# A change to a kernel

A Trainium2 kernel in Tile. Each change is traced through the code before it is run; then its result is given, and at the end why.

## The inputs

From the reference program:

~~~python
D_MODEL = 1024
BATCH = 1
SEQ = 1024
DEPTH = 1
GRID_W = 64
CTX_LEN = 256
D_MIX = D_MODEL
D_SGU = D_MIX // 2
SGU_HEADS = 4
SGU_HEAD_DIM = D_SGU // SGU_HEADS
CHUNK = 128
D_LRU = D_MIX - D_SGU
LRU_HEADS = 8
LRU_HEAD_DIM = D_LRU // LRU_HEADS
CONV_W = 4
CONV_PAD = (1, 2)
RG_C = 8.0
N_EXPERTS = 16
EC_FACTOR = 2
D_EXPERT = 2048
N_MOD = 6
D_IN = 2 * D_SGU + 2 * D_LRU
EPS = 1e-6
kernel_name = "hybrid_sgu_rglru_ecmoe_dit"
_drawn_inputs = setup_inputs
def setup_inputs(seed: int = 0) -> dict:
    key = jax.random.key(seed)
    ks = jax.random.split(key, 32)
    f32 = jnp.float32
    def nrm(k, shape, scale):
        return jax.random.normal(k, shape, f32) * scale
    a0 = jax.random.uniform(ks[20], (DEPTH, 2, D_LRU), f32, 0.9, 0.999)
    p = a0 ** (1.0 / RG_C)
    rg_lam = jnp.log(p) - jnp.log1p(-p)
    return {
        "x": nrm(ks[0], (BATCH, SEQ, D_MODEL), 1.0),
        "c": nrm(ks[1], (BATCH, D_MODEL), 1.0),
        "ctx": nrm(ks[2], (BATCH, CTX_LEN, D_MODEL), 1.0),
        "c_ctx": nrm(ks[3], (D_MODEL,), 1.0),
        "w_mod": nrm(ks[4], (DEPTH, D_MODEL, N_MOD * D_MODEL), 0.5 * D_MODEL ** -0.5),
        "b_mod": nrm(ks[5], (DEPTH, N_MOD * D_MODEL), 0.02),
        "norm1_g": 1.0 + nrm(ks[6], (DEPTH, D_MODEL), 0.02),
        "norm2_g": 1.0 + nrm(ks[7], (DEPTH, D_MODEL), 0.02),
        "w_in": nrm(ks[8], (DEPTH, D_MODEL, D_IN), D_MODEL ** -0.5),
        "sgu_g": 1.0 + nrm(ks[9], (DEPTH, D_SGU), 0.02),
        "sgu_w": nrm(ks[10], (DEPTH, SGU_HEADS, CHUNK, CHUNK), CHUNK ** -0.5),
        "sgu_b": 1.0 + nrm(ks[11], (DEPTH, SGU_HEADS, CHUNK), 0.02),
        "conv_w": nrm(ks[12], (DEPTH, CONV_W, D_LRU), CONV_W ** -0.5),
        "conv_b": nrm(ks[13], (DEPTH, D_LRU), 0.02),
        "rg_wa": nrm(ks[14], (DEPTH, 2, LRU_HEADS, LRU_HEAD_DIM, LRU_HEAD_DIM), LRU_HEAD_DIM ** -0.5),
        "rg_ba": nrm(ks[15], (DEPTH, 2, D_LRU), 0.02),
        "rg_wi": nrm(ks[16], (DEPTH, 2, LRU_HEADS, LRU_HEAD_DIM, LRU_HEAD_DIM), LRU_HEAD_DIM ** -0.5),
        "rg_bi": nrm(ks[17], (DEPTH, 2, D_LRU), 0.02),
        "rg_lam": rg_lam,
        "w_out": nrm(ks[18], (DEPTH, D_MIX, D_MODEL), D_MIX ** -0.5),
        "w_router": nrm(ks[19], (DEPTH, D_MODEL, N_EXPERTS), D_MODEL ** -0.5),
        "w1": nrm(ks[21], (DEPTH, N_EXPERTS, D_MODEL, D_EXPERT), D_MODEL ** -0.5),
        "w3": nrm(ks[22], (DEPTH, N_EXPERTS, D_MODEL, D_EXPERT), D_MODEL ** -0.5),
        "w2": nrm(ks[23], (DEPTH, N_EXPERTS, D_EXPERT, D_MODEL), D_EXPERT ** -0.5),
        "final_g": 1.0 + nrm(ks[24], (D_MODEL,), 0.02),
    }
def setup_inputs(seed=0):
    import zlib
    import numpy as np
    out = dict(_drawn_inputs(seed))
    spreads = {}
    factors = {'norm1_g': 4.958,
     'norm2_g': 8.0,
     'sgu_g': 8.0,
     'sgu_b': 8.0,
     'rg_ba': 8.0,
     'rg_bi': 8.0,
     'final_g': 2.839}
    for name, (base, spread) in spreads.items():
        noise = np.random.default_rng([zlib.crc32(name.encode()), seed]).standard_normal(out[name].shape)
        drawn = base * np.exp(spread * noise) if base else spread * noise
        out[name] = __import__('jax').numpy.asarray(drawn.astype(out[name].dtype))
    for name, factor in factors.items():
        out[name] = (out[name] * factor).astype(out[name].dtype)
    return out
~~~

## The kernel

This version passes the check below. Parts that the changes do not touch are left out, as marked.

~~~python
from contextlib import ExitStack
import concourse.bass as bass
import concourse.tile as tile
from concourse import mybir
from concourse._compat import with_exitstack
F32 = mybir.dt.float32
F32R = mybir.dt.float32r
BF = mybir.dt.bfloat16
I32 = mybir.dt.int32
AF = mybir.ActivationFunctionType
OP = mybir.AluOpType
AX = mybir.AxisListType
S = 1024
D = 1024
CTX = 256
NE = 16
FE = 2048
P = 128
CAP = 128
EPS = 1e-6
RAW = 12
LA = 2
class Two:
    def __init__(self, tiles, n):
        self.tiles, self.n = tiles, n
    def __getitem__(self, ix):
        i = ix[1]
        if isinstance(i, slice):
            h = i.start // self.n
            assert (i.stop - 1) // self.n == h
            i = slice(i.start - h * self.n, i.stop - h * self.n)
        else:
            h, i = divmod(i, self.n)
        return self.tiles[h][(ix[0], i) + tuple(ix[2:])]
@with_exitstack
def hybrid_layer(ctx, tc, x, c, ctxt, c_ctx, w_mod, b_mod, norm1_g, norm2_g, w_in, sgu_g, sgu_w,
# ... lines 37 to 39 left out
    V, A, PE, G = nc.vector, nc.scalar, nc.tensor, nc.gpsimd
    x = x[0]
    ctxt = ctxt[0]
    out = out[0]
    w_mod, w_in, w_out, w_router = w_mod[0], w_in[0], w_out[0], w_router[0]
    w1, w3, w2 = w1[0], w3[0], w2[0]
    con = ctx.enter_context(tc.tile_pool(name="con", bufs=1))
    rawp = ctx.enter_context(tc.tile_pool(name="raw", bufs=RAW))
    psp = ctx.enter_context(tc.tile_pool(name="ps", bufs=8, space=bass.MemoryType.PSUM))
    drp = ctx.enter_context(tc.tile_pool(name="dr", bufs=1, space=bass.MemoryType.DRAM))
    ctx.enter_context(tc.manual_schedule())
    x2d = drp.tile([S, D], F32, name="x2d")
    hx2d = drp.tile([S, D], F32, name="hx2d")
    def bank(shape, name):
        return psp.tile(shape, F32, name=name, tag="bk")
    def raw(shape, dt, name):
        return rawp.tile(shape, dt, name=name, tag="raw")
    def raw2(shape, dt, name):
        n = shape[1] // 2
        return Two([raw([shape[0], n] + shape[2:], dt, name) for _ in range(2)], n)
    units, ready, pieces = [], {}, []
    nsplit, nused = [0], [0]
    def load_next(n=1, queue=nc.sync):
        for _ in range(n):
            which, w, e, u = pieces.pop(0)
            q, h = divmod(u, 2)
            r = 4096 // w.shape[2]
            t = raw([P, 2048], F32, "raw")
            src = w[e, q * P * r:(q + 1) * P * r, :].rearrange("(p k) f -> p (k f)", p=P)
            queue.dma_start(t, src[:, h * 2048:(h + 1) * 2048])
            units.append(((which, e, u), t))
    def plan(which, w, e):
        pieces.extend((which, w, e, u) for u in range(8))
    def load(which, w, e):
        plan(which, w, e)
        while pieces:
            load_next()
    def presplit(n, eng, pool=None):
        while nsplit[0] < min(len(units), n):
            s = units[nsplit[0]][1]
            hi = (pool or sp).tile([P, 2048], F32R, name="hi")
            lo = (pool or sp).tile([P, 2048], F32R, name="lo")
            A.activation(hi, s, AF.Copy)
            eng.tensor_tensor(lo, s, hi, op=OP.subtract)
            ready[nsplit[0]] = (hi, lo)
            nsplit[0] += 1
    def unit(key):
        n = nused[0]
        nused[0] += 1
        assert units[n][0] == key
        presplit(max(n + 1 + LA, min(n + 3 + LA, 8)), V)
        return ready.pop(n)
    plan("1", w1, 0)
    plan("3", w3, 0)
    ph1 = ExitStack()
    wbs, bps, p0s = ExitStack(), ExitStack(), ExitStack()
    wb = wbs.enter_context(tc.tile_pool(name="wb", bufs=2, side="right"))
    bp = bps.enter_context(tc.tile_pool(name="bp", bufs=1, side="right"))
    p0 = p0s.enter_context(tc.tile_pool(name="p0", bufs=1, side="right"))
    prm = p0.tile([72, P], F32, name="prm")
    prm2 = p0.tile([56, P], F32, name="prm2")
# ... lines 101 to 106 left out
    def wblk(n):
        if n // 2 not in wraw:
            t = wb.tile([P, 8, 2 * P], F32, name="wraw")
            col = wcols[n // 2]
            nc.sync.dma_start(t, w_in[:, col:col + 2 * P].rearrange("(k p) f -> p k f", p=P))
            wraw[n // 2] = t
        return wraw[n // 2][:, :, (n % 2) * P:(n % 2 + 1) * P]
    wm0 = {}
    ctx_sb = p0.tile([P, 2, D], F32, name="ctx_sb")
# ... lines 116 to 126 left out
    jp = con.tile([P, P], I32, name="jp")
    G.iota(jp, pattern=[[1, P]], base=0, channel_multiplier=-1)
    ident = con.tile([P, P], F32, name="ident")
    V.tensor_scalar(ident, jp, 0.0, None, op0=OP.is_equal)
    iota_s = con.tile([P, P], F32, name="iota_s")
    G.iota(iota_s, pattern=[[1, P]], base=0, channel_multiplier=0,
           allow_small_or_imprecise_dtypes=True)
    tv = con.tile([P, 8, NE, 2], F32, name="tv")
# ... lines 135 to 144 left out
    ones = con.tile([P, 2], F32, name="ones")
    V.memset(ones, 1.0)
    pos = con.tile([P, 8, NE], F32, name="pos")
    epst = con.tile([P, 1], F32, name="epst")
    V.memset(epst, EPS)
    stat = con.tile([P, 3, 10], F32, name="stat")
    prmT = con.tile([P, P], F32, name="prmT")
    cc = p0.tile([P, 16], F32, name="cc")
    pp = bank([P, P], "pp")
    PE.transpose(pp[:, :16], prm[:16], ident[:16, :16])
    V.tensor_copy(cc, pp[:, :16])
    def rstd(dst, ssq, m, n, gap=lambda: None):
        V.tensor_scalar(m, ssq, 1.0 / n, EPS, op0=OP.mult, op1=OP.add)
        A.activation(dst, m, AF.Ln)
        A.activation(dst, dst, AF.Exp, scale=-0.5)
        gap()
        V.tensor_mul(m, m, dst)
        gap()
        V.tensor_mul(m, m, dst)
        gap()
        V.tensor_scalar(m, m, -0.5, 1.5, op0=OP.mult, op1=OP.add)
        gap()
        V.tensor_mul(dst, dst, m)
    cs = con.tile([P, 8, 2], F32, name="cs")
    sc = p0.tile([P, 16], F32, name="sc")
    A.activation(sc, cc, AF.Exp, scale=-1.0)
    V.tensor_scalar(sc, sc, 1.0, None, op0=OP.add)
# ... lines 172 to 174 left out
    cs4 = p0.tile([P, 8, 4], F32R, name="cs4")
    V.tensor_copy(cs4[:, :, 0:2], cs)
    V.tensor_sub(cs4[:, :, 2:4], cs, cs4[:, :, 0:2])
    mrow = p0.tile([4, 2048], F32, name="mrow")
    junk = p0.tile([P, D], F32, name="junk")
    def row_sq(v, o):
        A.activation(junk, v, AF.Square, accum_out=stat[:, 0, o:o + 1])
    def row_ln(o, n):
        G.tensor_scalar(stat[:, 1, o:o + n], stat[:, 0, o:o + n], 1.0 / D, EPS, op0=OP.mult, op1=OP.add)
        A.activation(stat[:, 2, o:o + n], stat[:, 1, o:o + n], AF.Ln)
        A.activation(stat[:, 2, o:o + n], stat[:, 2, o:o + n], AF.Exp, scale=-0.5)
    def row_nr(o, n):
        m, r = stat[:, 1, o:o + n], stat[:, 2, o:o + n]
        G.tensor_tensor(m, m, r, op=OP.mult)
        G.tensor_tensor(m, m, r, op=OP.mult)
        G.tensor_scalar(m, m, -0.5, 1.5, op0=OP.mult, op1=OP.add)
        G.tensor_tensor(r, r, m, op=OP.mult)
    def row_nrm(v, o):
        V.tensor_scalar(v, v, stat[:, 2, o:o + 1], None, op0=OP.mult)
    lam = prmT[:, 72:80]
    lt = p0.tile([P, 4, 8], F32, name="lt")
    c8 = con.tile([P, 2, 8], F32, name="c8")
# ... lines 197 to 214 left out
    def wsplit(n, eng=V):
        t = wblk(n)
        hi = wb.tile([P, 8, P], F32R, name="wh")
        lo = wb.tile([P, 8, P], F32R, name="wl")
        A.activation(hi, t, AF.Copy)
        eng.tensor_tensor(lo, t, hi, op=OP.subtract)
        return hi, lo
    pm = [bank([4, 512], "pm") for _ in range(4)]
    ctr = []
    def ctx_t(kp):
        p = bank([P, 2, CTX], "tp")
        for j in range(2):
            k = 2 * kp + j
            for t in range(2):
                PE.transpose(p[:, j, t * P:(t + 1) * P], ctx_sb[:, t, k * P:(k + 1) * P], ident)
        ctr.append(p)
    for k in range(8):
        hi = p0.tile([P, 2048], F32R, name="mhi", bufs=2)
        lo = p0.tile([P, 2048], F32R, name="mlo", bufs=2)
        for c0, n_ in (((0, 4),) if k < 7 else ((0, 1), (1, 1), (2, 1), (3, 1))):
            sl = slice(c0 * 512, (c0 + n_) * 512)
            A.activation(hi[:, sl], wm0[k][:, sl], AF.Copy)
# ... lines 237 to 255 left out
    for n in range(4):
        (A.copy if n % 2 else V.tensor_copy)(mrow[:, n * 512:(n + 1) * 512], pm[n])
    w_ = [wsplit(0), wsplit(1, G)]
    pt = bank([P, 16, 4], "pmt")
    for j in range(16):
        PE.transpose(pt[:, j], mrow[:, j * P:(j + 1) * P], ident[:4, :4])
    ctx_t(3)
    modc = con.tile([P, 16, 2], F32, name="modc")
    V.tensor_tensor(modc, pt[:, :, 0:2], prmT[:, 16:32].unsqueeze(2).to_broadcast([P, 16, 2]), op=OP.add)
    V.tensor_tensor(modc, pt[:, :, 2:4], modc, op=OP.add)
    A1 = con.tile([P, 8, 2], F32, name="A1")
    V.scalar_tensor_tensor(A1, modc[:, 8:16, :], 1.0,
# ... lines 268 to 274 left out
    NR = 6
    ring0 = p0.tile([P, NR, 512], F32, name="mt")
    later, nring = [], [0]
    def drain(n):
        while len(later) > n:
            later.pop(0)()
    def modsplit(srcs, k, s, hi, lo):
        w = 512 // len(srcs)
        n = nring[0]
        t = ring0[:, n % NR]
        for j, src in enumerate(srcs):
            d, sc_, sh_ = t[:, j * w:(j + 1) * w], A1[:, k + j, s:s + 1], sh1[:, k + j, s:s + 1]
            if n in (8, 9, 10, 11, 15, 19):
                A.activation(d, src, AF.Identity, bias=sh_, scale=sc_)
            else:
                V.tensor_scalar(d, src, sc_, sh_, op0=OP.mult, op1=OP.add)
        A.activation(hi, t, AF.Copy)
        if n % 4 == 1 and n > 3:
            G.tensor_tensor(lo, t, hi, op=OP.subtract)
        else:
            later.append(lambda: V.tensor_sub(lo, t, hi))
        nring[0] += 1
        drain(1)
    def cm_mm(p, w, act):
        for k in range(8):
            PE.matmul(p, w[0][:, k], act[0][:, k], start=(k == 0), stop=False)
            PE.matmul(p, w[1][:, k], act[0][:, k], start=False, stop=False)
            PE.matmul(p, w[0][:, k], act[1][:, k], start=False, stop=(k == 7))
    XX, XBT, GS, UU = {}, {}, {}, {}
    mcol = con.tile([P, 4, 8], F32, name="mcol")
    todo = [(g, k) for g in (0, 2, 1, 3) for k in range(8)]
    nload, ndone = [0], [0]
    def mod_load():
        n = nload[0]
        if n < len(todo):
            g, k = todo[n]
            nc.sync.dma_start(ring[:, n % 3], w_mod[k * P:(k + 1) * P, (2 + g) * D:(3 + g) * D])
            nload[0] += 1
    def mod_rows(cnt=1):
        for _ in range(cnt):
            n = ndone[0]
            k = todo[n][1]
            macc, row = ring[:, 3], ring[:, n % 3]
            if k == 0:
                V.tensor_scalar(macc, row, cs[:, k, 0:1], None, op0=OP.mult)
            else:
                V.scalar_tensor_tensor(macc, row, cs[:, k, 0:1], macc, op0=OP.mult, op1=OP.add)
            ndone[0] += 1
            mod_load()
    def mod_cols():
        g = todo[ndone[0] - 1][0]
        p = bank([P, 8, 2], "pm")
        for j in range(8):
            PE.matmul(p[:, j], ring[:, 3, j * P:(j + 1) * P], ones, start=True, stop=True)
        V.tensor_tensor(mcol[:, g], p[:, :, 0], prmT[:, 32 + 8 * g:40 + 8 * g], op=OP.add)
    def xx_mm(b, part, w):
        p = bank([P, 512], "px")
        if part == 0:
            p = p[:, :CTX]
        cm_mm(p, w, (hcT, hxT.get(0), hxT.get(1))[part])
        XX[b, part] = p
    xp = [bank([P, 2, CTX], "px")]
    XX[0, 0], XX[1, 0] = xp[0][:, 0], xp[0][:, 1]
    for hf in range(2):
        hxT[hf] = (raw2([P, 8, 512], F32R, "hxh"), raw2([P, 8, 512], F32R, "hxl"))
    tsrc = {}
    def t_step(u):
        if u < 4:
            tsrc[u] = ctr[u]
            return
        hf, k = divmod(u - 4, 8)
        tsrc[u] = bank([P, 512], "tp")
        for t in range(4):
            PE.transpose(tsrc[u][:, t * P:(t + 1) * P], xh[hf][:, t, k * P:(k + 1) * P], ident)
    def m_step(u):
        p = tsrc.pop(u)
        if u < 4:
            modsplit([p[:, 0], p[:, 1]], 2 * u, 1, hcT[0][:, 2 * u:2 * u + 2].rearrange("p a b -> p (a b)"),
                     hcT[1][:, 2 * u:2 * u + 2].rearrange("p a b -> p (a b)"))
        else:
            hf, k = divmod(u - 4, 8)
            modsplit([p], k, 0, hxT[hf][0][:, k], hxT[hf][1][:, k])
# ... lines 357 to 369 left out
    def sq(t):
        row_sq(xh[t // 4][:, t % 4], t)
    def nrm(*ts):
        for t in ts:
            row_nrm(xh[t // 4][:, t % 4], t)
    def ln(o, n):
        row_ln(o, n)
        row_nr(o, n)
    def lam_all():
        pp = bank([P, 56], "pp")
        PE.transpose(pp, prm2, ident[:56, :56])
        V.tensor_copy(prmT[:, 72:], pp)
        lam_consts()
# ... lines 383 to 385 left out
    after = {1: lambda: (sq(2), sq(3), nrm(0, 1)), 2: lambda: ln(2, 2), 3: lambda: nrm(2, 3),
             4: lambda: sq(4), 5: lambda: sq(5), 6: lambda: sq(6), 7: lambda: (sq(7), ln(4, 4)),
             8: lambda: nrm(4), 9: lambda: (nrm(5), lam_all()), 10: lambda: nrm(6), 11: lambda: nrm(7)}
    done = [0, 0]
    def x_steps(*upto):
        for n in range(2):
            while done[n] <= upto[n]:
                x_step(done[n], n)
                done[n] += 1
# ... lines 395 to 404 left out
    pu = ph1.enter_context(tc.tile_pool(name="pu", bufs=1))
    uT = pu.tile([P, 4, S], F32, name="uT")
    hs = raw2([P, 4, S], F32, "hs")
    gts = ExitStack()
    gp = gts.enter_context(tc.tile_pool(name="gp", bufs=1, side="right"))
    gwh = gp.tile([P, 4, P], F32R, name="gwh")
    gwl = gp.tile([P, 4, P], F32R, name="gwl")
    G.memset(gwh.bitcast(F32), 0.0)
    G.memset(gwl.bitcast(F32), 0.0)
    XB = CTX + S
    gwr = {}
    def load_gw(b):
        t = gp.tile([P, 2, 2, 64], F32, name="gwr", bufs=2)
        for ty, src in enumerate((rg_wa, rg_wi)):
            for hh in range(2):
                nc.sync.dma_start(t[hh * 64:(hh + 1) * 64, ty], src[0, :, 2 * b + hh].rearrange("d i j -> i d j"))
        gwr[b] = t
    def conv(b, part):
        p = XX.pop((b, part))
        if part == 0:
            XBT[b] = gp.tile([P, XB], F32, name="xb", bufs=2)
# ... lines 426 to 430 left out
        def cw(j):
            return prmT[:, 104 + 4 * j + b:105 + 4 * j + b]
        A.activation(dst, p, AF.Identity, bias=prmT[:, 120 + b:121 + b], scale=cw(1))
# ... lines 434 to 439 left out
    XS = {}
    def xb_split(b):
        xb = XBT[b]
        xbh = bp.tile([P, XB], F32R, name="xbh", tag="bh")
        xbl = bp.tile([P, XB], F32R, name="xbl", tag="bl")
        A.activation(xbh, xb, AF.Copy)
        V.tensor_sub(xbl, xb, xbh)
        XS[b] = (xbh, xbl)
    def gw_split(b):
        gr_ = gwr.pop(b)
        for hh in range(2):
            pr_ = slice(hh * 64, (hh + 1) * 64)
            s_ = gr_[pr_].rearrange("p a c j -> p (a c) j")
            A.activation(gwh[pr_, :, pr_], s_, AF.Copy)
            V.tensor_sub(gwl[pr_, :, pr_], s_, gwh[pr_, :, pr_])
    def gates_a(b):
        xb = XBT.pop(b)
        xbh, xbl = XS.pop(b)
        r = gp.tile([P, 2, XB], F32, name="gr")
        i = gp.tile([P, 2, XB], F32, name="gi")
        t = gp.tile([P, 2, XB], F32, name="gt")
        def mm(p, m, s0, n):
            PE.matmul(p, gwh[:, m], xbh[:, s0:s0 + n], start=True, stop=False)
            PE.matmul(p, gwl[:, m], xbh[:, s0:s0 + n], start=False, stop=False)
            PE.matmul(p, gwh[:, m], xbl[:, s0:s0 + n], start=False, stop=True)
# ... lines 465 to 478 left out
        for dr in range(2):
            j = 4 * dr + b
            q = bp.tile([P, XB], F32, name="gq", tag="bh")
# ... lines 482 to 485 left out
    def gates_sqrt(b):
        t = GS[b][2]
        if b < 3:
            gw_split(b + 1)
        A.activation(t[:, 0], t[:, 0], AF.Sqrt)
        if b < 3:
            xb_split(b + 1)
        A.activation(t[:, 1], t[:, 1], AF.Sqrt)
    def gates_b(b):
        r, i, t = GS.pop(b)
        for dr in range(2):
            V.tensor_mul(i[:, dr], i[:, dr], t[:, dr])
            o, a, d = i[:, dr], r[:, dr], i[:, dr]
            if dr:
                o, a, d = o[:, ::-1], a[:, ::-1], d[:, ::-1]
            V.tensor_tensor_scan(o, a, d, 0.0, op0=OP.mult, op1=OP.add)
        V.tensor_add(hs[:, b], i[:, 0, CTX:], i[:, 1, :S])
    def cm_block(n, w):
        UU[n] = [bank([P, 512], "pu") for _ in range(2)]
        for hf in range(2):
            cm_mm(UU[n][hf], w, hxT[hf])
    def u_evac(b):
        p = UU.pop(4 + b)
        for hf in range(2):
            A.activation(uT[:, b, hf * 512:(hf + 1) * 512], p[hf], AF.Copy)
    def load_wv(h):
        t = wb.tile([P, 8, 2 * P], F32, name="wvr", tag="wraw")
        nc.sync.dma_start(t, w_in[:, 512 + h * 256:768 + h * 256].rearrange("(k p) f -> p k f", p=P))
        return t
# ... lines 515 to 564 left out
    pr = ph1.enter_context(tc.tile_pool(name="pr", bufs=1))
    recT = [pr.tile([P, 4, S], F32R, name=n) for n in ("rech", "recl")]
    wvs = ExitStack()
    wvp = wvs.enter_context(tc.tile_pool(name="wvp", bufs=1, side="right"))
    wv = {}
    def split_wv(h, t):
        if h == 0:
            hi = wvp.tile([P, 8, 2 * P], F32R, name="wvh")
            lo = wvp.tile([P, 8, 2 * P], F32R, name="wvl")
# ... lines 574 to 577 left out
        else:
            wv[h] = []
            for k in range(0, 8, 4):
                hi = wb.tile([P, 4, 2 * P], F32R, name="wvh1", tag="wh")
                lo = wb.tile([P, 4, 2 * P], F32R, name="wvl1", tag="wl")
# ... lines 583 to 585 left out
    GG = {}
    def g_gelu(b, hf):
        t = pr.tile([P, 512], F32, name="gg", bufs=2)
        A.activation(t, UU[8 + b][hf], AF.Gelu_apprx_tanh)
        (V if hf else G).tensor_tensor(t, t, hs[:, b, hf * 512:(hf + 1) * 512], op=OP.mult)
        GG[b, hf] = t
    def g_split(b, hf):
        t = GG.pop((b, hf))
        sl = slice(hf * 512, (hf + 1) * 512)
        A.activation(recT[0][:, b, sl], t, AF.Copy)
        V.tensor_sub(recT[1][:, b, sl], t, recT[0][:, b, sl])
    def g_evac(*bs, rows=0):
        hv = [(b, hf) for b in bs for hf in (1, 0)]
        for n, (b, hf) in enumerate(hv):
            if n > 1:
                g_split(*hv[n - 2])
            g_gelu(b, hf)
            mod_rows(rows)
        g_split(*hv[-2])
        g_split(*hv[-1])
    def row_bcast(dst, col):
        for h in range(2):
            p = bank([P, 512], "rb")
            for j in range(4):
                PE.transpose(p[:, j * P:(j + 1) * P],
                             col[:, 4 * h + j:4 * h + j + 1].to_broadcast([P, P]), ident)
            A.activation(dst[h] if isinstance(dst, list) else dst[:, h * 512:(h + 1) * 512], p, AF.Copy)
# ... lines 613 to 615 left out
    g1row = [wvp.tile([P, 512], F32, name=f"g1row{n}") for n in range(2)]
# ... lines 617 to 620 left out
    pv = ph1.enter_context(tc.tile_pool(name="pv", bufs=1))
    vst = pv.tile([P, 3, 32], F32, name="vst")
    PV = {}
    def v_mm(t, h):
        if h == 0:
            PV[t] = bank([P, 512], "pv")
        hi, lo = hxT[t // 4]
        ts = slice((t % 4) * P, (t % 4 + 1) * P)
        o = PV[t][:, h * 256:(h + 1) * 256]
        for k in range(8):
            wh, wl = wv[h][k]
            PE.matmul(o, hi[:, k, ts], wh, start=(k == 0), stop=False)
            PE.matmul(o, hi[:, k, ts], wl, start=False, stop=False)
            PE.matmul(o, lo[:, k, ts], wh, start=False, stop=(k == 7))
    def v_evac(t):
        p = PV.pop(t)
        A.activation(gv[:, t], p, AF.Gelu_apprx_tanh)
        junk = psp.tile([P, 512], F32, name="junk2", tag="bk")
        for h in range(4):
            A.activation(junk[:, h * P:(h + 1) * P], gv[:, t, h * P:(h + 1) * P], AF.Square,
                         accum_out=vst[:, 0, 4 * t + h:4 * t + h + 1])
    def v_norm(h):
        rstd(vst[:, 2, 16 * h:16 * h + 16], vst[:, 0, 16 * h:16 * h + 16], vst[:, 1, 16 * h:16 * h + 16], P)
        for t in range(4 * h, 4 * h + 4):
            g3 = gv[:, t].rearrange("p (h c) -> p h c", h=4)
            V.tensor_tensor(g3, g3, vst[:, 2, 4 * t:4 * t + 4].unsqueeze(2).to_broadcast([P, 4, P]),
                            op=OP.mult)
    SPA = {}
    def spatial_mm(t):
        SPA[t] = p = bank([P, 4, P], "ss")
        for h in range(4):
            PE.matmul(p[:, h], gv[:, t, h * P:(h + 1) * P], wsT[:, h], start=True, stop=True)
    def spatial_ew(t, eng=None):
        p = SPA.pop(t)
        for h in range(4):
            V.scalar_tensor_tensor(gv[:, t, h * P:(h + 1) * P], p[:, h], prmT[:, 124 + h:125 + h],
                                   brow[:, h], op0=OP.mult, op1=OP.add)
        (eng or G).tensor_tensor(uT[:, :, t * P:(t + 1) * P], uT[:, :, t * P:(t + 1) * P],
                        gv[:, t].rearrange("p (h c) -> p h c", h=4), op=OP.mult)
    YH = {}
    def y_split(t):
        yh = pe_.tile([P, 4, P], F32R, name="yh", bufs=2)
        yl = pe_.tile([P, 4, P], F32R, name="yl", bufs=2)
        A.activation(yh, uT[:, :, t * P:(t + 1) * P], AF.Copy)
        (G if t else V).tensor_tensor(yl, uT[:, :, t * P:(t + 1) * P], yh, op=OP.subtract)
        YH[t] = (yh, yl)
    wo = {}
    def load_wo(h):
        return [(k, load_wo2(h, k)) for k in (0, 2)]
    def load_wo2(h, k):
        t = wb.tile([P, 2, D], F32, name="wor", tag="wraw")
        nc.sync.dma_start(t, w_out[h * 512 + k * P:h * 512 + (k + 2) * P].rearrange("(k p) f -> p k f", p=P))
        return t
    def scale_wo(h, ts):
        for k, t in ts:
            for n in range(2):
                v = t[:, :, n * 512:(n + 1) * 512]
                G.tensor_tensor(v, v, g1row[n][:, None, :].to_broadcast([P, 2, 512]), op=OP.mult)
    def split_wo(h, ts):
        wo[h] = (raw2([P, 4, D], F32R, "woh"), raw2([P, 4, D], F32R, "wol"))
        hi, lo = wo[h]
        for k0, t in ts:
            for k in range(2):
                A.activation(hi[:, k0 + k], t[:, k], AF.Copy)
                V.tensor_sub(lo[:, k0 + k], t[:, k], hi[:, k0 + k])
    wsr = wb.tile([P, 4, P], F32, name="wsr", tag="wraw")
# ... lines 687 to 696 left out
    wsT, brow = [pr.tile([P, 512], F32, name="gg", bufs=2).rearrange("p (h q) -> p h q", h=4) for _ in range(2)]
    nc.sync.dma_start(brow.rearrange("p a b -> p (a b)"),
                      bass.AP(tensor=sgu_b.tensor, offset=sgu_b.offset, ap=[[0, P], [1, 512]]))
    p = bank([P, 4, P], "ws")
    for h in range(4):
# ... lines 702 to 730 left out
    split_wo(0, wor0)
    wvs.close()
    wbs.close()
    pes = ExitStack()
    pe_ = pes.enter_context(tc.tile_pool(name="pe", bufs=1, side="right"))
    y_split(0)
# ... lines 737 to 740 left out
    A2 = pe_.tile([P, D], F32, name="A2row")
    SH2 = pe_.tile([P, D], F32, name="SH2row")
    a2c = pe_.tile([P, 8], F32, name="a2c")
    wr = pe_.tile([P, 8, NE], F32, name="wr")
# ... lines 745 to 747 left out
    def x_load(t):
        XR[t] = pe_.tile([P, D], F32, name="xr", bufs=2)
        nc.sync.dma_start(XR[t], x[t * P:(t + 1) * P])
    x_load(0)
    x_load(1)
    load_next(2)
    affs = tv[:, :, :, 1]
    ss = pe_.tile([P, 8, 8], F32, name="ss8")
    groups = ((0,), (1, 2), (3, 4), (5,), (6,), (7,))
    WS, SS = [[pe_.tile([P, 64], F32, name=f"{c_}{i}") for i in range(2)] for c_ in "WS"]
    for w in WS:
        G.memset(w, 0.0)
    WS, SS = [[v_[i % 2][:64 * len(g_)] for i, g_ in enumerate(groups)] for v_ in (WS, SS)]
    tri = pe_.tile([P, P], BF, name="tri")
    V.tensor_scalar(tri, jp, 0.0, None, op0=OP.is_gt)
    oneb = pe_.tile([P, P], BF, name="oneb")
    G.memset(oneb, 1.0)
    pre = [pe_.tile([P, 2, 12, NE], BF, name=f"pre{i}") for i in range(4)]
    for v in pre:
        G.memset(v, 0.0)
    def out_mm(t, h, ks=range(4), ns=(0, 1)):
        ts = slice(t * P, (t + 1) * P)
        if t not in PW:
            PW[t] = [bank([P, 512], "pw") for _ in range(2)]
        yh, yl = (recT[0][:, :, ts], recT[1][:, :, ts]) if h else YH[t]
        pw = PW[t]
        wh, wl = wo[h]
        for k in ks:
# ... lines 776 to 780 left out
            for n in ns:
                PE.matmul(pw[n], yl[:, k], wh[:, k, n * 512:(n + 1) * 512], start=False, stop=en)
    fills = []
    fills2, done2 = [], [0]
    def fill(n=1):
        for _ in range(n):
            if fills and not callable(fills[0]) and done2[0] >= fills[0]:
                fills.pop(0)
            if fills and callable(fills[0]):
                fills.pop(0)()
            if fills2:
                fills2.pop(0)()
                done2[0] += 1
    def wait2():
        fills.append(done2[0] + len(fills2))
    def res_add(t, n):
        xr = XR[t][:, n * 512:(n + 1) * 512]
        V.tensor_add(xr, PW[t][n], xr)
    def qkp(v, q0, nq):
        return v[:, q0 * 256:(q0 + nq) * 256].rearrange("t (q k p) -> t q p k", q=nq, k=2)
    def qpk(v, q0, nq):
        return v[:, q0 * 256:(q0 + nq) * 256].rearrange("t (q p k) -> t q p k", q=nq, k=2)
    def scaled(dst, v, q0, nq):
        G.tensor_tensor(qkp(dst, q0, nq), qpk(v, q0, nq), qpk(A2, q0, nq), op=OP.mult)
    def norm2_a(t):
        xr = XR[t]
        for n in range(2):
            res_add(t, n)
        TM[t] = pe_.tile([P, D], F32, name="tm")
        scaled(TM[t], xr, 0, 4)
        nc.sync.dma_start(x2d[t * P:(t + 1) * P], xr)
        H2[t] = pe_.tile([P, D], F32, name="hx2", bufs=2)
        A.activation(H2[t], xr, AF.Square, accum_out=ss[:, t, 0:1])
    def norm2_b(t):
        hx2 = H2[t]
        tm = TM.pop(t)
        rstd(ss[:, t, 1:2], ss[:, t, 0:1], ss[:, t, 2:3], D, fill)
        fill()
        V.scalar_tensor_tensor(hx2, tm, ss[:, t, 1:2], SH2, op0=OP.mult, op1=OP.add)
        nc.sync.dma_start(hx2d[t * P:(t + 1) * P], hx2)
    HT, PL = {}, {}
    def router_t(t, hs=(0, 1)):
        hx2 = H2[t]
        if t not in HT:
            HT[t] = pe_.tile([P, 8, P], F32, name="hxT2")
        for h in hs:
            p = bank([P, 4, P], "ht")
            for k in range(4):
                PE.transpose(p[:, k], hx2[:, (4 * h + k) * P:(4 * h + k + 1) * P], ident)
            A.activation(HT[t][:, 4 * h:4 * h + 4], p, AF.Copy)
    def router_mm(t):
        hT = HT.pop(t)
        PL[t] = pl = bank([P, NE], "pl")
        for k in range(8):
            PE.matmul(pl, hT[:, k], wr[:, k], start=(k == 0), stop=(k == 7))
    def router_sm(t):
        pl = PL.pop(t)
        V.tensor_reduce(ss[:, t, 4:5], pl, axis=AX.X, op=OP.max, negate=True)
        ex = pe_.tile([P, NE], F32, name="ex", bufs=2)
        A.activation(ex, pl, AF.Exp, bias=ss[:, t, 4:5], accum_out=ss[:, t, 5:6])
        fill()
        V.reciprocal(ss[:, t, 6:7], ss[:, t, 5:6])
        fill()
        V.tensor_scalar(affs[:, t], ex, ss[:, t, 6:7], None, op0=OP.mult)
    def router_w(t):
        pt = bank([NE, P], "pt")
        PE.transpose(pt, affs[:, t], ident)
        i = [t in g_ for g_ in groups].index(True)
        w, st = WS[i], 32 * len(groups[i])
        o = 32 * (t - groups[i][0])
        for h in range(2):
            A.activation(w[o + st * h:o + st * h + NE], pt[:, h * 64:(h + 1) * 64], AF.Copy)
    def bt(n, f):
        nm = "bt" if f is fills else "bt2"
        return pe_.tile([n, CAP], F32, name=nm, bufs=3)
    def q_bitonic(n, v, dst, f=fills):
        h = CAP // 2
        while h:
            o = dst if h == 1 else bt(n, f)
            def step(o=o, v=v, h=h):
                a = v.rearrange("p (n two h) -> p n two h", two=2, h=h)
                b = o.rearrange("p (n two h) -> p n two h", two=2, h=h)
                V.tensor_tensor(b[:, :, 0], a[:, :, 0], a[:, :, 1], op=OP.max)
                V.tensor_tensor(b[:, :, 1], a[:, :, 0], a[:, :, 1], op=OP.min)
            f.append(step)
            v = o
            h //= 2
    def q_sort(i, dst, f=fills):
        s, w = SS[i], WS[i]
        n = s.shape[0] // 2
        for r in range(0, 64, 8):
            f.append(lambda r=r: V.max(s[:, r:r + 8], w))
            if r + 8 < 64:
                f.append(lambda r=r: V.match_replace(w, s[:, r:r + 8], w, -1.0))
        c_ = pe_.tile([n, CAP], F32, name="bc" if f is fills else "bc2")
        def join():
            V.tensor_copy(c_[:, 64:][:, ::-1], s[n:])
            V.tensor_copy(c_[:, :64], s[:n])
        f.append(join)
        q_bitonic(n, c_, dst, f)
    def q_fold(s, dst):
        z = pe_.tile([32, CAP], F32, name="bz")
        m = bt(32, fills)
        fills.append(lambda: V.tensor_copy(z[:, ::-1], s[32:64]))
        fills.append(lambda: V.tensor_tensor(m, s[:32], z, op=OP.max))
        q_bitonic(32, m, dst)
    def q_merge(a, b, dst, f=fills):
        m = bt(32, f)
        f.append(lambda: V.tensor_tensor(m, a, b[:, ::-1], op=OP.max))
        q_bitonic(32, m, dst, f)
    LP = pe_.tile([64, CAP], F32, name="LP")
    LS = [pe_.tile([32, CAP], F32, name=f"LS{i}") for i in range(2)]
    L1, L3, L4, L5 = [pe_.tile([32, CAP], F32, name=f"L{i}") for i in (1, 3, 4, 5)]
# ... lines 894 to 900 left out
    tm = pe_.tile([P, D], F32, name="tm")
    row_bcast(tm, mcol[:, 1])
    V.tensor_copy(qkp(SH2, 0, 4), qpk(tm, 0, 4))
    fgc = con.tile([P, 8], F32, name="fgc")
    fgr = pe_.tile([8, P], F32, name="fgr", tag="bc")
# ... lines 906 to 941 left out
    xr, hx2, tm = XR[7], pe_.tile([P, D], F32, name="hx2", bufs=2), pe_.tile([P, D], F32, name="tm")
# ... lines 943 to 971 left out
    fill(1)
    ph1.close()
    tvr = ctx.enter_context(tc.tile_pool(name="tvp", bufs=1)).tile([P, 8, NE, 4], F32R, name="tvr")
    sp = ctx.enter_context(tc.tile_pool(name="sp", bufs=LA + 1))
# ... lines 976 to 987 left out
    for h in range(2):
        sl = slice(h * 512, (h + 1) * 512)
        V.scalar_tensor_tensor(hx2[:, sl], tm[:, sl], rs, SH2[:, sl], op0=OP.mult, op1=OP.add)
        router_t(7, (h,))
    nc.sync.dma_start(hx2d[7 * P:], hx2)
    load_next(2)
    presplit(1, G)
    router_mm(7)
    fill(12)
    router_sm(7)
    router_w(7)
    A.activation(tvr[:, :, :, 1], affs, AF.Copy)
    for i in (0, 3):
        A.activation(tvr[:, :, :, i], tv[:, :, :, 0], AF.Copy)
    assert not fills
    q_sort(5, L5)
    while fills or fills2:
        fill()
    presplit(2, G)
    m = bt(32, fills)
    V.tensor_tensor(m, LS[0], L5[:, ::-1], op=OP.max)
    T = pe_.tile([32, 1], F32, name="T")
    V.tensor_reduce(T, m, axis=AX.X, op=OP.min)
    V.tensor_sub(tvr[:, :, :, 2], affs, tvr[:, :, :, 1])
    pb = bank([P, 32], "pb")
    PE.transpose(pb, T.to_broadcast([32, P]), ident[:32, :32])
    tbb = pb[:, None, :NE].to_broadcast([P, 8, NE])
    ge = pe_.tile([P, 2, 8, NE], F32, name="ge")
    V.tensor_tensor(pre[0][:, 0, 4:], affs, tbb, op=OP.is_gt)
    V.tensor_tensor(pre[0][:, 1, 4:], affs, tbb, op=OP.is_equal)
    for i in range(3):
        V.tensor_add(pre[i + 1][:, :, 4:], pre[i][:, :, 4:], pre[i][:, :, 4 - 2 ** i:12 - 2 ** i])
# ... lines 1020 to 1025 left out
    PE.matmul(pq, oneb, pre[3][:, 0, 11:12].to_broadcast([P, 8, NE]), start=False, stop=True)
    gt, eq = ge[:, 0], ge[:, 1]
    FAR = 4096.0
    V.scalar_tensor_tensor(gt, pg, -FAR, pre[0][:, 0, 4:], op0=OP.add, op1=OP.mult)
    V.scalar_tensor_tensor(eq, pq, -FAR, pre[0][:, 1, 4:], op0=OP.add, op1=OP.mult)
    V.scalar_tensor_tensor(pos, gt, FAR, eq, op0=OP.add, op1=OP.add)
    presplit(3, G)
    pes.close()
    mp = ctx.enter_context(tc.tile_pool(name="mp", bufs=1))
    sxs = ExitStack()
    sx = sxs.enter_context(tc.tile_pool(name="sx", bufs=2))
    xe, ix, xT, sg, hT = {}, {}, {}, {}, {}
    OH = {}
    def route_oh(e):
        oh = mp.tile([P, 8, P], F32R, name="oh", tag="xe", bufs=2)
        V.tensor_tensor(oh, iota_s[:, None, :].to_broadcast([P, 8, P]),
                        pos[:, :, e:e + 1].to_broadcast([P, 8, P]), op=OP.is_equal)
        OH[e] = oh
    def route(e):
        oh = OH.pop(e)
        p = bank([P, 4], "pr")
        for t in range(8):
            PE.matmul(p, oh[:, t], tvr[:, t, e, :], start=(t == 0), stop=(t == 7))
        i = mp.tile([P, 1], I32, name="ix", bufs=4)
        g = mp.tile([P, 1], F32, name="gate", bufs=4)
        V.tensor_copy(i, p[:, 0:1])
        V.tensor_reduce(g, p[:, 1:3], axis=AX.X, op=OP.add)
        if e == NE - 1:
            V.tensor_copy(ixf, p[:, 0:1])
        ix[e] = (i, g)
        xe[e] = mp.tile([P, D], F32, name="xe", bufs=2)
        G.indirect_dma_start(out=xe[e], out_offset=None, in_=hx2d,
                             in_offset=bass.IndirectOffsetOnAxis(ap=i[:, :1], axis=0))
    def transpose_x(e):
        pool = mb if e % 2 else mp
        hi = pool.tile([P, 8, P], F32R, name="xth")
        lo = pool.tile([P, 8, P], F32R, name="xtl")
        for h in range(2):
            p = bank([P, 4, P], "xp")
            for k in range(4):
                PE.transpose(p[:, k], xe[e][:, (4 * h + k) * P:(4 * h + k + 1) * P], ident)
            A.activation(hi[:, 4 * h:4 * h + 4], p, AF.Copy)
            V.tensor_sub(lo[:, 4 * h:4 * h + 4], p, hi[:, 4 * h:4 * h + 4])
        xT[e] = (hi, lo)
    def up(which, e, mid):
        pt = [bank([P, 512], "h" + which) for _ in range(4)]
        hi, lo = xT[e]
        for k in range(8):
            wh, wl = unit((which, e, k))
            for bs in (((0, 1), (2, 3)) if k == 0 else ((0, 1, 2, 3),)):
                for b in bs:
                    PE.matmul(pt[b], hi[:, k], wh[:, b * 512:(b + 1) * 512], start=(k == 0), stop=False)
                for b in bs:
                    PE.matmul(pt[b], hi[:, k], wl[:, b * 512:(b + 1) * 512], start=False, stop=False)
                for b in bs:
                    PE.matmul(pt[b], lo[:, k], wh[:, b * 512:(b + 1) * 512], start=False, stop=(k == 7))
            if k in mid:
                mid[k]()
        return pt
    def silu(e, pt):
        sg[e] = []
        for b in range(4):
            s = mb.tile([P, 4, P], F32, name="sg", bufs=4)
            A.activation(s.rearrange("t j p -> t p j"), pt[b].rearrange("t (p j) -> t p j", j=4), AF.Silu)
            sg[e].append(s)
    def hidden(e, pt):
        for b in range(4):
            s = sg[e][b]
            V.tensor_mul(s, s, pt[b].rearrange("t (p j) -> t j p", j=4))
    def transpose_h(e, bs):
        for b in bs:
            p = bank([P, 4, P], "hp")
            for j in range(4):
                PE.transpose(p[:, j], sg[e][b][:, j], ident)
            hi = mb.tile([P, 4, P], F32R, name="hth", bufs=4)
            lo = mb.tile([P, 4, P], F32R, name="htl", bufs=4)
            A.activation(hi, p, AF.Copy)
            V.tensor_sub(lo, p, hi)
            hT[e, b] = (hi, lo)
    def down(e, mid={}):
        pt = [bank([P, 512], "ye") for _ in range(2)]
        for u in range(8):
            wh, wl = unit(("2", e, u))
            hi, lo = hT[e, u // 2]
            for j2 in range(2):
                j = (u % 2) * 2 + j2
                st_, en = (u == 0 and j2 == 0), (u == 7 and j2 == 1)
                for n in range(2):
                    PE.matmul(pt[n], hi[:, j], wh[:, j2 * 1024 + n * 512:j2 * 1024 + n * 512 + 512],
                              start=st_, stop=False)
                for n in range(2):
                    PE.matmul(pt[n], hi[:, j], wl[:, j2 * 1024 + n * 512:j2 * 1024 + n * 512 + 512],
                              start=False, stop=False)
                for n in range(2):
                    PE.matmul(pt[n], lo[:, j], wh[:, j2 * 1024 + n * 512:j2 * 1024 + n * 512 + 512],
                              start=False, stop=en)
            if u in mid:
                mid[u]()
        ye = mb.tile([P, D], F32, name="ye")
        i, g = ix[e]
        for n in range(2):
            V.scalar_tensor_tensor(ye[:, n * 512:(n + 1) * 512], pt[n], g, g2row[:, n * 512:(n + 1) * 512],
                                   op0=OP.mult, op1=OP.mult)
        if e + 1 < NE:
            G.indirect_dma_start(out=x2d, out_offset=bass.IndirectOffsetOnAxis(ap=i[:, :1], axis=0),
                                 in_=ye, in_offset=None, compute_op=OP.add)
        return ye
    load_next(2)
    route_oh(0)
    route(0)
    load_next(1, G)
    while pieces:
        load_next()
    presplit(4, V, sx)
    route_oh(1)
    presplit(5, V, sx)
    g2row = mp.tile([P, D], F32, name="g2row")
    row_bcast(g2row, mcol[:, 3])
    transpose_x(0)
    p1 = up("1", 0, {1: lambda: route(1)})
    sxs.close()
    mb = ctx.enter_context(tc.tile_pool(name="mb", bufs=1))
    silu(0, p1)
    ixf = mp.tile([P, 1], F32, name="ixf")
    for e in range(NE):
# ... lines 1151 to 1162 left out
        if nxt:
            mid[2] = lambda: transpose_x(e + 1)
        if e + 2 < NE:
            mid[3] = lambda: route_oh(e + 2)
            mid[6] = lambda: route(e + 2)
        if nxt:
            hidden(e, up("3", e, mid))
            p1 = up("1", e + 1, {2: lambda: transpose_h(e, (0, 1)), 4: lambda: transpose_h(e, (2, 3))})
            silu(e + 1, p1)
            if e + 2 < NE:
                down(e)
        else:
            A.preload_act_table_set("sqrt_and_others")
            iw = mp.tile([P, S], F32, name="iw", tag="xe", bufs=2)
            G.iota(iw, pattern=[[1, S]], base=0, channel_multiplier=0, allow_small_or_imprecise_dtypes=True)
            ohT = mp.tile([P, S], F32R, name="ohT", tag="xth")
            V.tensor_scalar(ohT, iw, ixf, None, op0=OP.is_equal)
            fg = mp.tile([P, D], F32, name="fg", tag="xe", bufs=2)
            row_bcast(fg, fgc)
            hidden(e, up("3", e, mid))
            down(e - 1, {u: lambda b=b: transpose_h(e, (b,)) for b, u in enumerate((1, 3, 5, 7))})
    xf = [raw2([P, 4, D], F32, "xf") for _ in range(2)]
    fs = mp.tile([P, 3, 8], F32, name="fs")
    for q in range(4):
        nc.sync.dma_start(xf[q // 2][:, q % 2 * 2:q % 2 * 2 + 2],
                          x2d[q * 256:(q + 1) * 256].rearrange("(t p) d -> p t d", p=P))
    ye = down(NE - 1)
    yh = mb.tile([P, D], F32R, name="yh", tag="xth")
    yl = mb.tile([P, D], F32R, name="yl", tag="xtl")
# ... lines 1192 to 1195 left out
    FP, XS = {}, {}
    def spread(t, add):
        v = xf[t // 4][:, t % 4]
        FP[t] = [bank([P, 512], "fp") for _ in range(2)]
        for n in range(2):
            sl = slice(n * 512, (n + 1) * 512)
            p = FP[t][n]
            if add:
                PE.matmul(p, ident, v[:, sl], start=True, stop=False)
            PE.matmul(p, ohT[:, t * P:(t + 1) * P], yh[:, sl], start=not add, stop=False)
            PE.matmul(p, ohT[:, t * P:(t + 1) * P], yl[:, sl], start=False, stop=True)
        if add:
            XS[t] = FP[t]
    def residual(t):
        v = xf[t // 4][:, t % 4]
        for n in range(2):
            V.tensor_add(v[:, n * 512:(n + 1) * 512], v[:, n * 512:(n + 1) * 512], FP[t][n])
        XS[t] = [v]
    fo = {}
    def square(t):
        if t not in fo:
            fo[t] = raw([P, 2, D], F32, "fo")
        w = D // len(XS[t])
        for n, v in enumerate(XS[t]):
            A.activation(fo[t][:, 1, n * w:(n + 1) * w], v, AF.Square, accum_out=fs[:, n, t:t + 1])
        m = epst
        if len(XS[t]) > 1:
            m = fs[:, 0, t:t + 1]
            A.activation(m, m, AF.Identity, bias=epst, scale=1.0 / D)
        A.activation(fs[:, 2, t:t + 1], fs[:, len(XS[t]) - 1, t:t + 1], AF.Sqrt, bias=m, scale=1.0 / D)
    GM = set()
    def gains(t):
        fo[t] = raw([P, 2, D], F32, "fo")
        G.tensor_tensor(fo[t][:, 0], XS[t][0], fg, op=OP.mult)
        GM.add(t)
    def finish(t):
        o, r = fo[t][:, 0], fs[:, 2, t:t + 1]
        V.reciprocal(r, r)
        w = D // len(XS[t])
        for n, v in enumerate(XS[t]):
            sl = slice(n * w, (n + 1) * w)
            if t in GM:
                V.tensor_scalar(o, o, r, None, op0=OP.mult)
            else:
                V.scalar_tensor_tensor(o[:, sl], v, r, fg[:, sl], op0=OP.mult, op1=OP.mult)
        nc.sync.dma_start(out[t * P:(t + 1) * P], o)
# ... lines 1242 to 1271 left out
_INS = ['x', 'c', 'ctx', 'c_ctx', 'w_mod', 'b_mod', 'norm1_g', 'norm2_g', 'w_in', 'sgu_g', 'sgu_w',
        'sgu_b', 'conv_w', 'conv_b', 'rg_wa', 'rg_ba', 'rg_wi', 'rg_bi', 'rg_lam', 'w_out', 'w_router',
        'w1', 'w3', 'w2', 'final_g']
_OUTS = [((1, 1024, 1024), 'float32')]
def kernel(**inputs):
# ... lines 1277 to 1283 left out
    for name in _INS:
        a = _np.ascontiguousarray(inputs[name])
        arrays[f"in_{name}_dram"] = a
        args.append(nc.dram_tensor(f"in_{name}_dram", a.shape, _mybir.dt.from_np(a.dtype),
                                   kind="ExternalInput").ap())
    for i, (shape, dtype) in enumerate(_OUTS):
        dt = _mybir.dt.from_np(_np.dtype(dtype))
        args.append(nc.dram_tensor(f"out_{i}_dram", shape, dt, kind="ExternalOutput").ap())
# ... lines 1292 to 1294 left out
    got = tuple(r.results[0][f"out_{i}_dram"] for i in range(len(_OUTS)))
    return got[0]
~~~

## The check

Each version is built for the chip and then run in the instruction-level simulator with its race detector on. The run must end, and the outputs must be finite and agree with the reference within bounds. A version can fail by a data race, a semaphore race, a deadlock, NaN or inf, wrong values, a read of memory that it has not written, or a refusal by the build. The simulator fills memory that was never written with NaN and refuses most reads of bytes that still belong to an earlier tile. Tile gives a tile its slot at its first write; tiles of one tag take their slots in the order in which the code first writes them, while other ready work may be reordered; a deadlock over slots is found when the kernel is built.

## Change 1, to the kernel above

~~~diff
--- before.py
+++ after.py
@@ -991,7 +991,7 @@
         router_t(7, (h,))
     nc.sync.dma_start(hx2d[7 * P:], hx2)
     load_next(2)
-    presplit(1, G)
+    presplit(1, V)
     router_mm(7)
     fill(12)
     router_sm(7)
@@ -1001,14 +1001,13 @@
         A.activation(tvr[:, :, :, i], tv[:, :, :, 0], AF.Copy)
     assert not fills
     q_sort(5, L5)
+    fills.insert(8, lambda: V.tensor_sub(tvr[:, :, :, 2], affs, tvr[:, :, :, 1]))
     while fills or fills2:
         fill()
-    presplit(2, G)
     m = bt(32, fills)
     V.tensor_tensor(m, LS[0], L5[:, ::-1], op=OP.max)
     T = pe_.tile([32, 1], F32, name="T")
     V.tensor_reduce(T, m, axis=AX.X, op=OP.min)
-    V.tensor_sub(tvr[:, :, :, 2], affs, tvr[:, :, :, 1])
     pb = bank([P, 32], "pb")
     PE.transpose(pb, T.to_broadcast([32, P]), ident[:32, :32])
     tbb = pb[:, None, :NE].to_broadcast([P, 8, NE])
@@ -1029,7 +1028,6 @@
     V.scalar_tensor_tensor(gt, pg, -FAR, pre[0][:, 0, 4:], op0=OP.add, op1=OP.mult)
     V.scalar_tensor_tensor(eq, pq, -FAR, pre[0][:, 1, 4:], op0=OP.add, op1=OP.mult)
     V.scalar_tensor_tensor(pos, gt, FAR, eq, op0=OP.add, op1=OP.add)
-    presplit(3, G)
     pes.close()
     mp = ctx.enter_context(tc.tile_pool(name="mp", bufs=1))
     sxs = ExitStack()
@@ -1082,12 +1080,13 @@
             if k in mid:
                 mid[k]()
         return pt
+    def silu1(e, pt, b):
+        s = mb.tile([P, 4, P], F32, name="sg", bufs=4)
+        A.activation(s.rearrange("t j p -> t p j"), pt[b].rearrange("t (p j) -> t p j", j=4), AF.Silu)
+        sg.setdefault(e, []).append(s)
     def silu(e, pt):
-        sg[e] = []
         for b in range(4):
-            s = mb.tile([P, 4, P], F32, name="sg", bufs=4)
-            A.activation(s.rearrange("t j p -> t p j"), pt[b].rearrange("t (p j) -> t p j", j=4), AF.Silu)
-            sg[e].append(s)
+            silu1(e, pt, b)
     def hidden(e, pt):
         for b in range(4):
             s = sg[e][b]
@@ -1168,9 +1167,10 @@
         if nxt:
             hidden(e, up("3", e, mid))
             p1 = up("1", e + 1, {2: lambda: transpose_h(e, (0, 1)), 4: lambda: transpose_h(e, (2, 3))})
-            silu(e + 1, p1)
             if e + 2 < NE:
-                down(e)
+                down(e, {u: lambda b=b: silu1(e + 1, p1, b) for b, u in enumerate((0, 2, 4, 6))})
+            else:
+                silu(e + 1, p1)
         else:
             A.preload_act_table_set("sqrt_and_others")
             iw = mp.tile([P, S], F32, name="iw", tag="xe", bufs=2)
~~~

### Trace

1. The diff, in order.
 - `presplit(1, G)` becomes `presplit(1, V)`: the subtract that writes unit 0's `lo` moves to the Vector engine.
 - `fills.insert(8, ...)` carries the write of `tvr[:, :, :, 2]`, and the later direct `V.tensor_sub` goes. `presplit(2, G)` goes.
 - `presplit(3, G)` before `pes.close()` goes.
 - `silu` is divided into `silu1` per block, tag "sg", bufs=4.
 - In the expert loop the four `silu1(e + 1, p1, b)` calls move into `down(e)` at u = 0, 2, 4, 6. The e = 14 trip keeps `silu`.

2. Is unit 0's split on the Vector engine legal? `lo`, `s` and `hi` are [128, 2048] SBUF tiles starting at partition 0, with F32 input and F32R output. Later calls already give V the same operands. `s` is a DMA destination from `load_next`, and Tile orders the read behind it. Nothing breaks here.

3. Does the inserted subtract read written bytes? `affs[:, 7]` is written in `router_sm(7)`. `A.activation(tvr[:, :, :, 1], affs, AF.Copy)` also stands before it. After `assert not fills`, `q_sort(5, L5)` appends 8 `V.max`, 7 `match_replace`, a `join` and 7 bitonic steps, so 23 entries. Index 8 lies inside the max/replace chain. The entry is callable, so `fill` runs it, and `while fills or fills2` drains the list. Component 2 is read only by `route`, far later. Closed.

4. What is `nsplit[0]` at each later call? The loop is `while nsplit[0] < min(len(units), n)`. Before the change it was 1, 2, 3 after the three G calls. `presplit(4, V, sx)` therefore split only unit 3, and `presplit(5, V, sx)` only unit 4. That makes two `hi` and two `lo` tiles in `sx`, which is opened with `bufs=2`. Units 0, 1, 2 lay in `sp`, whose bufs is `LA + 1` = 3.

5. After the change `nsplit[0]` is 1 when `presplit(4, V, sx)` is reached. Is `len(units)` large enough to let the loop run on? `plan("1", w1, 0)` and `plan("3", w3, 0)` make 16 pieces, and `while pieces: load_next()` just before empties them, so `len(units)` is 16. The loop runs for units 1, 2 and 3, all with `pool=sx`:
 - unit 1: `sx` hi slot 0, lo slot 0;
 - unit 2: `sx` hi slot 1, lo slot 1;
 - unit 3: a third `hi` under a tag with two slots.
 `presplit(5, V, sx)` then asks for a fourth. `sp` holds unit 0 alone and has two free slots, but `(pool or sp)` does not turn to it.

6. When can unit 3's `hi` get a slot? Only after every access to unit 1's `hi`. Those accesses are the subtract for its `lo` and the matmuls on `wh` at k = 1 in `up("1", 0, ...)`: `PE.matmul(pt[b], hi[:, k], wh[...])` and the one with `lo[:, k]`. They take `hi, lo = xT[0]`.

7. Who writes `xT[0]`? `transpose_x(0)`, through `A.activation(hi[:, 4 * h:4 * h + 4], p, AF.Copy)` on the Scalar engine, and `V.tensor_sub` on the Vector engine. In the code that call stands after both `presplit` calls and after `row_bcast(g2row, ...)`, which also uses A. The Scalar queue in code order is: split unit 1, split unit 2, split unit 3 (waits for unit 1's matmuls), split unit 4, g2row copies, xT[0] copies. The matmuls of unit 1 wait for the xT[0] copies, which sit behind the waiting instruction. The PSUM skill page states that the ScalarE queue is strict FIFO, so nothing on the engine passes it. That closes a cycle.

8. Could the scheduler place the xT[0] copies first? The body is under `ctx.enter_context(tc.manual_schedule())`, which points to each engine keeping the order of the code. A check on that reading: at the loads, 16 raw units meet `RAW` = 12 slots, and the passing code had split only three by then. Unit 15's load thus waits for unit 3's split, later in the code. That wait sits on the sync queue, and the splits are on A and V, so it resolves without reordering within an engine. The new wait has its producer on the waiting engine itself, a different case. Only free reordering, on ACT and on V alike, would avoid it.

9. Could an omitted line advance `nsplit`? The omitted stretch ahead of `pq`'s last matmul is six lines that must set up `pg` and `pq`, and the old `presplit(3, G)` followed them. No printed line splits units 1 or 2 into `sp` between `presplit(1, V)` and `presplit(4, V, sx)`. The verdict rests on the printed lines.

10. With the three G calls reduced, raw loads of units 13 and 14 now wait for units 1 and 2, whose splits do get slots. Unit 15's load additionally waits on unit 3's split, which is stuck. This is a consequence, not another cause.

11. The `silu1` move: do the closures see the right values? `p1` and `e` are read when `down(e)` runs, in the same trip, and `b=b` is bound. `sg.setdefault(e + 1, [])` receives blocks 0 to 3 before `hidden(e + 1, ...)`. The four "sg" slots are held by sg[e], whose last reads are the transposes at k = 2 and k = 4 of the previous `up`, so they are free. PSUM: `p1` holds 4 banks and "ye" holds 2, giving 6 of 8. Trip e = 14 takes `silu(15, p1)`, and `down(14)` comes in the last trip. Closed.

12. Weighing: the one fault is the third `hi` in the two-slot `sx` pool, whose release lies behind it on the same engine. It depends on no timing. It would be met at slot assignment, as the build looks for slot deadlocks. The other new accesses close. The forecast is a deadlock over slots around `presplit(4, V, sx)`, with the residual doubt lying in how freely the builder may reorder the work on the Scalar and Vector engines.

Verdict before the run: it deadlocks (chance of passing: 7 in 100).

### Result

The version deadlocked.

~~~text
DeadlockException: Deadlock detected!
Tile hi_3917 (needed by I-3919, InstActivation from kernel.py::82) is waiting for a slot of tag 'hi' (without tag= or offset=, a tile's tag is its name) of pool 'sx' (bufs=2); all of that tag's slots are held by hi_3909, hi_3913.
Tile raw_3907 (needed by I-3908, InstDMACopy from kernel.py::69) is waiting for a slot of tag 'raw' (without tag= or offset=, a tile's tag is its name) of pool 'raw' (bufs=12); all of that tag's slots are held by raw_3309, raw_3564, raw_3566, raw_3568, raw_3570, raw_3677, raw_3679, raw_3722, raw_3724, raw_3882, raw_3884, raw_3905.
If the tiles on a line above must be live at the same time, raise bufs= for their tag or give some of them another tag.
  line 1292, in kernel: with _tile.TileContext(nc) as tc:
~~~

## Trying a fix

Steps 4 to 7 found this fault. hi_3909 and hi_3913 are units 1 and 2 in `sx` (bufs=2), and hi_3917 is unit 3. raw_3907, very likely unit 15, is the side wait of step 10. Units 1 and 2 must be split into `sp` first.

~~~diff
--- before.py
+++ after.py
@@ -1136,4 +1136,5 @@
     while pieces:
         load_next()
+    presplit(3, V)
     presplit(4, V, sx)
     route_oh(1)
~~~

`presplit(3, V)` puts units 1 and 2 beside unit 0 in the three slots of `sp`, so `sx` again receives only units 3 and 4. The splits stay on V and outside the routing chain. The remaining risk is that loads of units 13 and 14 still wait for later splits, one perhaps on the Pool queue, but those splits need nothing behind these loads. The moved `silu1` calls fit 6 of 8 banks. Passing is likely. Chance of passing: 90 in 100.

The patched version passed the check.

The run confirms that splitting units 1 and 2 into `sp` removes the deadlock, and that the rest of the change passes with it; the patched version was not run on a chip. The patch cures the fault. It gives up nothing that the change set out to do except that one split call returns, later and on V. The place before `pes.close()` would serve as well by the code, but no run tried it.

## Why change 1 failed

The deciding rule is that a tile waits for a slot while all slots of its tag in its pool are held, and that no wait may depend on work queued behind it on the same engine. The message states the first half, and the code order under `manual_schedule()` gives the second.

Before the change the G calls had advanced the shared counter, so each `sx` call split a single unit.

On a chip. The build stops while the instructions are being ordered, so no program exists and nothing reaches a chip.

The trace in hindsight. Step 5 decided it and holds: it counted the demand on `sx` that the message reports. Steps 6 and 7 hold too and supply the cycle through `xT[0]`.

The recounts agree: 8 + 7 + 1 + 7 = 23 entries in step 3, and 16 units over 12 slots in steps 8 and 10. The second line of the message lists 12 held `raw` tiles, which fits units 3 to 14, with unit 15 waiting.

Step 8 rested on a reading of `manual_schedule()`, and step 9 on six left-out lines. The first result settles both doubts: nothing was reordered to avoid the wait, and nothing unseen split units 1 and 2 beforehand. The pass of the patched version bears out steps 2, 3 and 11, which closed the other parts of the change.

To carry over. When a call that advances a shared counter is removed, recompute the counter at each later call that fills up to a total, and count how many tiles now fall into that call's own pool. Compare that with its bufs, and check whether the release of the first slot depends on later work of the engine that waits.
